# A change to a kernel

A Trainium2 kernel in Tile. Each change is traced through the code before it is run; then its result is given, and at the end why.

## The inputs

From the reference program:

~~~python
D_MODEL = 1024
BATCH = 1
SEQ = 512
DEPTH = 1
GRID_W = 64
CTX_LEN = 256
D_CONV = 1024
CONV_WIDTH = 31
N_HEADS = 8
QK_NOPE = 128
QK_ROPE = 64
V_DIM = 128
Q_LORA = 384
KV_LORA = 256
ROPE_THETA = 10000.0
Q_BLOCK = 128
ATTN_SCALE = (QK_NOPE + QK_ROPE) ** -0.5
D_FF = ((8 * D_MODEL // 3 + 255) // 256) * 256
EPS = 1e-6
_OFF_Q = 2 * D_CONV
_OFF_KV = _OFF_Q + Q_LORA
_OFF_KR = _OFF_KV + KV_LORA
_OFF_GATE = _OFF_KR + QK_ROPE
D_IN = _OFF_GATE + 2 * D_MODEL
kernel_name = "hybrid_conformer_mla_dit_block"
_first_inputs = setup_inputs
_narrow_inputs = setup_inputs
~~~

The reference program's inputs, by name, type and shape:

~~~text
x: float32 [1, 512, 1024]
c: float32 [1, 1024]
ctx: float32 [1, 256, 1024]
c_ctx: float32 [1024]
w_mod: float32 [1, 1024, 6144]
b_mod: float32 [1, 6144]
g_mix: float32 [1, 1024]
g_ffn: float32 [1, 1024]
w_in: float32 [1, 1024, 4800]
g_q: float32 [1, 384]
g_kv: float32 [1, 256]
w_uq: float32 [1, 384, 1536]
w_ukv: float32 [1, 256, 2048]
w_o_mla: float32 [1, 1024, 1024]
w_dw: float32 [1, 31, 1024]
b_dw: float32 [1, 1024]
ln_g: float32 [1, 1024]
ln_b: float32 [1, 1024]
w_pw: float32 [1, 1024, 1024]
w_out: float32 [1, 1024, 1024]
w_13: float32 [1, 1024, 5632]
w_2: float32 [1, 2816, 1024]
g_final: float32 [1024]
~~~

## The kernel

This version passes the check below.

~~~python
import itertools
from contextlib import ExitStack, contextmanager
import numpy as np
import concourse.bass as bass
import concourse.tile as tile
from concourse import mybir
from concourse._compat import with_exitstack
F32 = mybir.dt.float32
F32R = mybir.dt.float32r
AF = mybir.ActivationFunctionType
ALU = mybir.AluOpType
AX = mybir.AxisListType
ET = mybir.EngineType
PSUM = bass.MemoryType.PSUM
P = 128
D = 1024
KD = D // P
S = 512
C = 256
H = 8
TAPS = 31
PAD = TAPS // 2
FF = 2816
KF = FF // P
EPS = 1e-6
TAPS_LATER = 3000
WB = 512
W_BUFS = 6
CONV1 = 18
WK_AT = (0, 4)
MODS = (3, 3, 3)
MCOLS = (2, 4, 7)
POOL_TILES = (0, 2, 4)
CTX_LATER = 150
PE_KC = (2, 2, 2, 2, 2, 2, 2, 2)
WARM = (34, 9, 3)
SCALE = (128 + 64) ** -0.5
VEC = {}
_off = 0
for _n, _w in (("c", 8), ("cc", 8), ("b_mod", 48), ("g_mix", 8), ("g_ffn", 8), ("g_q", 3), ("g_kv", 2),
               ("b_dw", 8), ("ln_g", 8), ("ln_b", 8), ("g_final", 8), ("w_dw", 8 * TAPS)):
    VEC[_n] = (_off, _off + _w)
    _off += _w
NVEC = _off
@with_exitstack
def block_kernel(ctx: ExitStack, tc: tile.TileContext, I, out):
    nc = tc.nc
    pe, act, dve, pool, sp = nc.tensor, nc.scalar, nc.vector, nc.gpsimd, nc.sync
    cp = ctx.enter_context(tc.tile_pool(name="cp", bufs=1))
    wp = ctx.enter_context(tc.tile_pool(name="wp", bufs=3))
    ap = ctx.enter_context(tc.tile_pool(name="ap", bufs=61))
    tp = ctx.enter_context(tc.tile_pool(name="tp", bufs=3))
    sm = ctx.enter_context(tc.tile_pool(name="sm", bufs=4))
    bp = ctx.enter_context(tc.tile_pool(name="bp", bufs=4))
    pp = ctx.enter_context(tc.tile_pool(name="pp", bufs=1, space=PSUM))
    count = [0]
    def nm(s):
        count[0] += 1
        return f"{s}{count[0]}"
    @contextmanager
    def later(offset):
        tc.cur_priority += offset
        yield
        tc.cur_priority -= offset
    def slot(dt=F32, n=512):
        return ap.tile([P, n], dt, tag="act", name=nm("a"))
    def temp(n=512, dt=F32):
        return tp.tile([P, n], dt, tag="tmp", name=nm("t"))
    def small(n, tag="sm"):
        return sm.tile([P, n], F32, tag=f"{tag}{n}", name=nm("s"))
    def pair():
        return (bp.tile([P, 512], F32R, tag="ph", name=nm("ph"), bufs=3),
                bp.tile([P, 512], F32R, tag="pl", name=nm("pl"), bufs=3))
    def split_scaled(src, hi, lo):
        act.activation(hi, src, AF.Copy, scale=SCALE)
        dve.scalar_tensor_tensor(out=lo, in0=src, scalar=SCALE, in1=hi.bitcast(F32), op0=ALU.mult, op1=ALU.subtract)
    def split(src, hi, lo):
        act.copy(hi, src)
        dve.tensor_tensor(out=lo, in0=src, in1=hi.bitcast(F32), op=ALU.subtract)
    def load_w(src, n=1024):
        raw = wp.tile([P, n], F32, tag="wr", name=nm("wr"))
        sp.dma_start(out=raw, in_=src)
        return raw
    def w_slots(n):
        return tuple([wp.tile([P, WB], F32R, tag=t, name=nm(t), bufs=W_BUFS)[:, 0:min(WB, n - a)] for a in range(0, n, WB)]
                     for t in ("wh", "wl"))
    def wc(tiles, o, n=P):
        return tiles[o // WB][:, o % WB:o % WB + n]
    def w_hi(w, raw):
        for i, h in enumerate(w[0]):
            act.copy(h, raw[:, i * WB:i * WB + h.shape[-1]])
    def w_lo(w, raw):
        for i, (h, l) in enumerate(zip(*w)):
            dve.tensor_tensor(out=l, in0=raw[:, i * WB:i * WB + h.shape[-1]], in1=h.bitcast(F32), op=ALU.subtract)
    def split_w(raw, n=1024):
        w = w_slots(n)
        w_hi(w, raw)
        w_lo(w, raw)
        return w
    def wtile(src, n=1024):
        return split_w(load_w(src, n), n)
    def mm3(ps, wh, wl, ah, al, first, last):
        pe.matmul(ps, lhsT=wh, rhs=ah, start=first, stop=False)
        pe.matmul(ps, lhsT=wh, rhs=al, start=False, stop=False)
        pe.matmul(ps, lhsT=wl, rhs=ah, start=False, stop=last)
    def gemm(ps, w, acts, sl=slice(None)):
        wh, wl = w
        n = len(acts)
        for k, (ah, al) in enumerate(acts):
            mm3(ps, wc(wh, k * P), wc(wl, k * P), ah[:, sl], al[:, sl], k == 0, k == n - 1)
    vec = cp.tile([P, NVEC], F32, name="vec")
    sp.dma_start(out=vec, in_=I["vec"])
    cst = cp.tile([P, 768], F32, name="cst")
    rope_t, ident, stackm = cst[:, 0:512], cst[:, 512:640], cst[:, 640:768]
    def v(name, i=None, n=1):
        a, b = VEC[name]
        return vec[:, a:b] if i is None else vec[:, a + i:a + i + n]
    ones = cp.tile([P, P], F32, name="ones")
    dve.memset(ones, 1.0)
    mhalf = cp.tile([P, 4], F32, name="mhalf")
    dve.memset(mhalf, -0.5)
    mean_m = cp.tile([P, P], F32, name="mean_m")
    dve.memset(mean_m, 1.0 / D)
    sc = cp.tile([P, 16], F32, name="sc")
    act.activation(sc, vec[:, 0:16], AF.Silu)
    bm1 = cp.tile([P, 16], F32, name="bm1")
    dve.tensor_scalar(out=bm1[:, 0:8], in0=v("b_mod", 8, 8), scalar1=1.0, scalar2=None, op0=ALU.add)
    dve.tensor_scalar(out=bm1[:, 8:16], in0=v("b_mod", 32, 8), scalar1=1.0, scalar2=None, op0=ALU.add)
    wdw = cp.tile([P, KD * TAPS], F32, name="wdw")
    dve.tensor_scalar(out=wdw, in0=v("w_dw"), scalar1=0.5, scalar2=None, op0=ALU.mult)
    modc = cp.tile([P, 32], F32, name="modc")
    def rstd_cols(ps, n, nb):
        var = small(nb, "var")
        dve.tensor_scalar(out=var, in0=ps, scalar1=1.0 / n, scalar2=EPS, op0=ALU.mult, op1=ALU.add)
        r = small(nb, "rst")
        pool.tensor_tensor(out=r, in0=var, in1=mhalf[:, 0:nb], op=ALU.pow)
        return r
    def spread(r, nb, psp):
        dg = temp(nb * P)
        dve.tensor_tensor(
            out=dg.rearrange("p (b j) -> p b j", b=nb),
            in0=ident.unsqueeze(1).to_broadcast([P, nb, P]),
            in1=r.unsqueeze(2).to_broadcast([P, nb, P]), op=ALU.mult)
        bc = psp(nb * P)
        pe.matmul(bc, lhsT=ones, rhs=dg, start=True, stop=True)
        return bc
    def colsum(ps, sq, nb, first, last):
        for b in range(nb):
            pe.matmul(ps[:, b:b + 1], lhsT=sq[:, b * P:(b + 1) * P], rhs=ones[:, 0:1],
                      start=first and b == 0, stop=last and b == nb - 1)
    def ps_x(n=512):
        return pp.tile([P, 512], F32, tag="x", name=nm("px"), bufs=4)[:, 0:n]
    def ps_s():
        return pp.tile([P, 1024], F32, tag="s", name=nm("ps"), bufs=2)
    hx = [(slot(F32R), slot(F32R)) for _ in range(KD)]
    def wide():
        return bp.tile([P, 768], F32, tag="p", name=nm("p"))
    def mod_steps(c, after, acc):
        acc += [slot(), slot()]
        for kc in range(8):
            for e in range(2):
                md = wide()[:, 0:512]
                dve.tensor_copy(out=md[:, 0:1], in_=after[:, 0:1])
                sp.dma_start(out=md, in_=I["w_mod25"][c, kc, :, e * 512:e * 512 + 512])
                if kc:
                    dve.scalar_tensor_tensor(out=acc[e], in0=md, scalar=sc[:, kc:kc + 1], in1=acc[e], op0=ALU.mult, op1=ALU.add)
                else:
                    dve.tensor_scalar(out=acc[e], in0=md, scalar1=sc[:, kc:kc + 1], scalar2=None, op0=ALU.mult)
                yield
    def mod_chunk(c, after):
        acc = []
        pump(mod_steps(c, after, acc), 99)
        return acc
    def mod_cols(c, acc):
        ps = ps_x(8)
        for i in range(8):
            pe.matmul(ps[:, i:i + 1], lhsT=acc[i // 4][:, (i % 4) * P:(i % 4 + 1) * P], rhs=ones[:, 0:1], start=True, stop=True)
        col = modc[:, c * 8:c * 8 + 8]
        dve.tensor_tensor(out=col, in0=ps, in1=bm1[:, 8:16] if c == 2 else v("b_mod", 16 + c * 8, 8), op=ALU.add)
        if c == 0:
            dve.tensor_scalar(out=col, in0=col, scalar1=0.5, scalar2=None, op0=ALU.mult)
        elif c == 2:
            dve.tensor_tensor(out=col, in0=col, in1=v("g_ffn", 0, 8), op=ALU.mult)
    xs, mods, wq, hcs, mcs = [], [], [], [], []
    def load_mod(k):
        t = [slot() for _ in range(4)]
        for j in range(4):
            sp.dma_start(out=t[j], in_=I["w_mod01"][k, :, 2 * j:2 * j + 2, :])
        mods.append(t)
        t = wide()
        sp.dma_start(out=t, in_=I["w_q"][k])
        wq.append(t)
    ab = (ps_s(), ps_s())
    accx = [ab[j // 2][:, (j % 2) * 512:(j % 2) * 512 + 512] for j in range(4)] + [ps_x(), ps_x()]
    tiny = ps_x
    def token_rstd(srcs, n):
        nb = n // P
        ssq = slot(n=n)
        for k in range(KD):
            sq = ssq if k == 0 else temp(n)
            act.activation(sq, srcs[k], AF.Square)
            if k:
                dve.tensor_tensor(out=ssq, in0=ssq, in1=sq, op=ALU.add)
        st = tiny(nb)
        colsum(st, ssq, nb, True, True)
        bc = spread(rstd_cols(st, D, nb), nb, tiny)
        r = slot(n=n)
        act.copy(r, bc)
        return r
    def modulated(src, bc, ss, hi, lo, n):
        t = temp(n)
        dve.scalar_tensor_tensor(out=t, in0=src, scalar=ss[:, 1:2], in1=bc, op0=ALU.mult, op1=ALU.mult)
        act.activation(hi, t, AF.Identity, bias=ss[:, 0:1])
        dve.scalar_tensor_tensor(out=lo, in0=t, scalar=ss[:, 0:1], in1=hi.bitcast(F32), op0=ALU.add, op1=ALU.subtract)
    def slab(k, kc):
        return mods[k][kc // 2][:, (kc % 2) * 256:(kc % 2) * 256 + 256]
    gm, sss = [], {}
    def gemv(k, a, b):
        if a == 0:
            gm.append(bp.tile([P, 512], F32, tag="ph", name=nm("gm"), bufs=3)[:, 0:256] if PE_KC[k] < 8 else None)
        for kc in range(a, min(b, 8 - PE_KC[k])):
            if kc == 0:
                dve.tensor_scalar(out=gm[k], in0=slab(k, kc), scalar1=sc[:, kc:kc + 1], scalar2=None, op0=ALU.mult)
            else:
                dve.scalar_tensor_tensor(out=gm[k], in0=slab(k, kc), scalar=sc[:, kc:kc + 1],
                                         in1=gm[k], op0=ALU.mult, op1=ALU.add)
    def mod_sum(k, m=None, n=0):
        ps = tiny(2)
        for j in range(2):
            ops = [(slab(k, kc), sc[:, kc:kc + 1]) for kc in range(8 - n, 8)]
            if m is not None:
                ops.append((m, ones[:, 0:1]))
            for i, (l, r) in enumerate(ops):
                pe.matmul(ps[:, j:j + 1], lhsT=l[:, j * P:(j + 1) * P], rhs=r, start=i == 0, stop=i == len(ops) - 1)
        return ps
    def warm(n):
        ps = tiny(P)
        for _ in range(n):
            pe.matmul(ps, lhsT=ones, rhs=ones, start=True, stop=True)
    def shift_scale(k, ps):
        ss = small(2, "ss")
        dve.tensor_scalar(out=ss[:, 0:1], in0=ps[:, 0:1], scalar1=v("b_mod", k), scalar2=None, op0=ALU.add)
        dve.tensor_scalar(out=ss[:, 1:2], in0=ps[:, 1:2], scalar1=bm1[:, k:k + 1], scalar2=v("g_mix", k),
                          op0=ALU.add, op1=ALU.mult)
        return ss
    def ctx_scale(k, a, b):
        for kc in range(a, b):
            act.activation(slab(k, kc), slab(k, kc), AF.Copy, scale=sc[:, 8 + kc:9 + kc])
    def ctx_sum(k):
        md = mods[k]
        for i, j in ((0, 1), (2, 3), (0, 2)):
            pool.tensor_tensor(out=md[i], in0=md[i], in1=md[j], op=ALU.add)
        if k % 2 == 0:
            mcs.append(slot())
        pool.tensor_tensor(out=mcs[-1][:, k % 2 * 256:k % 2 * 256 + 256], in0=md[0][:, 0:256], in1=md[0][:, 256:512], op=ALU.add)
    kva, qa, kvac, cw = [], [], [], []
    conv, o_t = [None] * KD, [None] * H
    def mm_steps(ps, w, acts):
        wh, wl = w
        n = len(acts)
        for k, (ah, al) in enumerate(acts):
            a_, b_ = wc(wh, k * P), wc(wl, k * P)
            for i, (l, r) in enumerate(((a_, ah), (a_, al), (b_, ah))):
                pe.matmul(ps, lhsT=l, rhs=r, start=k == 0 and i == 0, stop=k == n - 1 and i == 2)
                yield
    def conv_steps(i, wg=None, wa=None):
        u = bp.tile([P, S + 2 * PAD], F32, tag="u", name=nm("u"), bufs=4)
        yield u
        ps = ps_x()
        yield from mm_steps(ps, wg or wtile(I["w_in"][3 + KD + i]), hx)
        sg = temp()
        act.activation(sg, ps, AF.Tanh, scale=0.5)
        ps = ps_x()
        yield from mm_steps(ps, wa or wtile(I["w_in"][3 + i]), hx)
        pool.memset(u[:, 0:PAD], 0.0)
        pool.memset(u[:, PAD + S:], 0.0)
        dve.scalar_tensor_tensor(out=u[:, PAD:PAD + S], in0=sg, scalar=1.0, in1=ps, op0=ALU.add, op1=ALU.mult)
    def pump(it, n):
        for _ in range(n):
            if next(it, it) is it:
                break
    def conv_gemm(i):
        it = conv_steps(i)
        u = next(it)
        pump(it, 99)
        return u
    def conv_taps(i, u):
        a = slot()
        conv[i] = a
        for j in range(TAPS):
            wcol = wdw[:, i * TAPS + j:i * TAPS + j + 1]
            if j == 0:
                (pool if i in POOL_TILES else dve).tensor_scalar(
                    out=a, in0=u[:, 0:S], scalar1=wcol, scalar2=v("b_dw", i), op0=ALU.mult, op1=ALU.add)
            elif i in POOL_TILES:
                t = bp.tile([P, S], F32, tag="tap", name=nm("tap"), bufs=1)
                pool.tensor_tensor(out=t, in0=u[:, j:j + S], in1=wcol.to_broadcast([P, S]), op=ALU.mult)
                pool.tensor_tensor(out=a, in0=a, in1=t, op=ALU.add)
            else:
                dve.scalar_tensor_tensor(out=a, in0=u[:, j:j + S], scalar=wcol, in1=a, op0=ALU.mult, op1=ALU.add)
    def evac(ps, n=512):
        h, l = slot(F32R), slot(F32R)
        split(ps, h, l)
        return h, l
    vt = {}
    def prep_v(wh, wl, g):
        tiles = []
        for j in range(3):
            ps = ps_x()
            for b in range(2):
                tb = 2 * j + b
                for k in range(2):
                    ah, al = kva[k] if tb < 4 else kvac[k]
                    o = (tb if tb < 4 else tb - 4) * P
                    dst = ps[:, b * 256:(b + 1) * 256]
                    rh, rl = wc(wh, k * 256, 256), wc(wl, k * 256, 256)
                    pe.matmul(dst, lhsT=ah[:, o:o + P], rhs=rh, start=k == 0, stop=False)
                    pe.matmul(dst, lhsT=ah[:, o:o + P], rhs=rl, start=False, stop=False)
                    pe.matmul(dst, lhsT=al[:, o:o + P], rhs=rh, start=False, stop=k == 1)
            tiles.append(evac(ps))
        vt[g] = tiles
    kt = {}
    def prep_kx(wh, wl):
        ps = ps_x()
        for k in range(2):
            o = 768 + k * P
            mm3(ps, wc(wh, o), wc(wl, o), kva[k][0], kva[k][1], k == 0, k == 1)
        return evac(ps)
    def prep_kc(wh, wl, h, kx):
        ps = ps_x(C)
        for k in range(2):
            o = 768 + k * P
            mm3(ps, wc(wh, o), wc(wl, o), kvac[k][0], kvac[k][1], k == 0, k == 1)
        kc = slot(F32R)
        split(ps, kc[:, 0:C], kc[:, C:2 * C])
        kt[h] = (kx, (kc[:, 0:C], kc[:, C:2 * C]))
    qt = {}
    def prep_q(wh, wl, h):
        ps = ps_x()
        for k in range(3):
            o = k * 256 + P
            mm3(ps, wc(wh, o), wc(wl, o), qa[k][0], qa[k][1], k == 0, k == 2)
        t = temp()
        dve.tensor_tensor(out=t, in0=ps, in1=rope_t, op=ALU.mult)
        ps = ps_x()
        for k in range(3):
            o = k * 256
            mm3(ps, wc(wh, o), wc(wl, o), qa[k][0], qa[k][1], k == 0, k == 2)
        qn = slot(F32R), slot(F32R)
        split_scaled(ps, *qn)
        ps = ps_x()
        pe.matmul(ps, lhsT=stackm, rhs=t, start=True, stop=True)
        qs = slot(F32R)
        act.activation(qs, ps, AF.Copy, scale=SCALE)
        dve.scalar_tensor_tensor(out=qs[64:128, :], in0=ps[64:128, :], scalar=SCALE, in1=qs[64:128, :].bitcast(F32),
                                 op0=ALU.mult, op1=ALU.subtract)
        qt[h] = (qn, qs)
    def prep(h):
        w = wtile(I["w_uq"][h])
        prep_q(*w, h)
        prep_kc(*w, h, prep_kx(*w))
        if h % 2 == 0:
            prep_v(*wtile(I["w_uv"][h // 2], 512), h // 2)
    def scores(h, qb):
        (qh, ql), qs = qt[h]
        (kxh, kxl), (kch, kcl) = kt[h]
        s = ps_s()
        q0 = qb * P
        for i, (l, rx_, rc_) in enumerate((
                (qh, kxh, kch), (qh, kxl, kcl), (ql, kxh, kch),
                (qs, krh, krc[:, 0:C]), (qs, krl, krc[:, C:2 * C]))):
            pe.matmul(s[:, 0:512], lhsT=l[:, q0:q0 + P], rhs=rx_, start=i == 0, stop=i == 4)
            pe.matmul(s[:, 512:768], lhsT=l[:, q0:q0 + P], rhs=rc_, start=i == 0, stop=i == 4)
        nmx = small(1, "nmx")
        dve.reduce_max(nmx, s[:, 0:768], axis=AX.X, negate=True)
        p = wide()
        den = small(1, "den")
        act.activation(p, s[:, 0:768], AF.Exp, bias=nmx, accum_out=den)
        r = small(1, "r")
        dve.reciprocal(r, den)
        act.activation(p, p, AF.Copy, scale=r)
        return p
    def attend(h, ps_):
        g, e = h // 2, h % 2
        po = ps_x()
        for kb in range(6):
            pt = ps_x()
            for qb in range(4):
                pe.transpose(pt[:, qb * P:(qb + 1) * P], ps_[qb][:, kb * P:(kb + 1) * P], ident)
            ph, pl = pair()
            split(pt, ph, pl)
            vh, vl = vt[g][kb // 2]
            o = (kb % 2) * 256 + e * P
            mm3(po, vh[:, o:o + P], vl[:, o:o + P], ph, pl, kb == 0, kb == 5)
        a = slot()
        act.copy(a, po)
        o_t[h] = a
    def conv_tile(i):
        u = conv_gemm(i)
        with later(TAPS_LATER):
            conv_taps(i, u)
    def gate_w(i, after=None):
        raw = wp.tile([P, D], F32, tag="wr", name=nm("wr"))
        if after is not None:
            act.copy(raw[:, 0:1], after[:, 0:1])
        sp.dma_start(out=raw, in_=I["w_in"][i])
        return split_w(raw)
    def gate(i, after=None, w=None):
        w = w or gate_w(i, after)
        ps = ps_x()
        gemm(ps, w, hx)
        t = slot()
        act.activation(t, ps, AF.Tanh, scale=0.5)
        return t
    sg_mla = [None] * KD
    def gate_mla(i, after=None, w=None):
        sg_mla[i] = gate(19 + KD + i, after, w)
    with tc.manual_schedule(engines={ET.PE, ET.DVE, ET.Activation, ET.Pool, ET.SP}):
        for k in range(KD):
            t = slot()
            sp.dma_start(out=t, in_=I["xT"][:, k, :])
            xs.append(t)
        load_mod(0)
        sp.dma_start(out=cst, in_=I["cst"])
        load_mod(1)
        load_mod(2)
        load_mod(3)
        ssq = slot()
        for k in range(KD):
            sq = ssq if k == 0 else temp()
            act.activation(sq, xs[k], AF.Square)
            if k:
                dve.tensor_tensor(out=ssq, in0=ssq, in1=sq, op=ALU.add)
        warm(WARM[0])
        st = tiny(4)
        colsum(st, ssq, 4, True, True)
        warm(WARM[1])
        w = w_slots(768)
        w_hi(w, wq[0])
        gemv(0, 0, 2)
        r = rstd_cols(st, D, 4)
        gemv(0, 2, 5)
        bc = spread(r, 4, tiny)
        gemv(0, 5, 8)
        rx = slot()
        act.copy(rx, bc)
        ps = mod_sum(0, gm[0], PE_KC[0])
        warm(WARM[2])
        w_lo(w, wq[0])
        for k in range(KD):
            nxt = k + 1 < KD
            if k + 4 < KD:
                load_mod(k + 4)
            if k == 1:
                cs = [slot() for _ in range(4)]
                for j in range(4):
                    sp.dma_start(out=cs[j], in_=I["ctxT"][:, j, :])
                ctxs = [cs[i // 2][:, (i % 2) * C:(i % 2) * C + C] for i in range(KD)]
            if k == 4:
                load_c = [load_w(I["w_in"][3 + o]) for o in (KD, 0, KD + 1, 1)]
            ctx_scale(k, 0, 3)
            if nxt:
                gemv(k + 1, 0, 3)
                w2 = w_slots(768)
                w_hi(w2, wq[k + 1])
            ss = shift_scale(k, ps)
            hh, hl = hx[k]
            t = temp()
            dve.scalar_tensor_tensor(out=t, in0=xs[k], scalar=ss[:, 1:2], in1=rx, op0=ALU.mult, op1=ALU.mult)
            act.activation(hh, t, AF.Identity, bias=ss[:, 0:1])
            if nxt:
                gemv(k + 1, 3, 5)
            dve.scalar_tensor_tensor(out=hl, in0=t, scalar=ss[:, 0:1], in1=hh.bitcast(F32), op0=ALU.add, op1=ALU.subtract)
            if nxt:
                gemv(k + 1, 5, 8)
                w_lo(w2, wq[k + 1])
            if k >= KD - 2:
                cw.append(split_w(load_c[k - KD + 2]))
            ctx_scale(k, 3, 8)
            ctx_sum(k)
            for j in range(6):
                pe.matmul(accx[j], lhsT=wc(w[0], j * P), rhs=hh, start=k == 0, stop=False)
            if nxt:
                ps = mod_sum(k + 1, gm[k + 1], PE_KC[k + 1])
            for j in range(6):
                pe.matmul(accx[j], lhsT=wc(w[1], j * P), rhs=hh, start=False, stop=False)
            for j in range(6):
                pe.matmul(accx[j], lhsT=wc(w[0], j * P), rhs=hl, start=False, stop=k == KD - 1)
            if nxt:
                w = w2
        def squares(srcs, n):
            o = []
            for p_ in srcs:
                sq = slot(n=n)
                act.activation(sq, p_, AF.Square)
                o.append(sq)
            return o
        def added(o):
            for sq in o[1:]:
                dve.tensor_tensor(out=o[0], in0=o[0], in1=sq, op=ALU.add)
            return o[0]
        def sums(ssq, n):
            st = tiny(n // P)
            colsum(st, ssq, n // P, True, True)
            return st
        def diag(r, n):
            dg = slot(n=n)
            dve.tensor_tensor(
                out=dg.rearrange("p (b j) -> p b j", b=n // P),
                in0=ident.unsqueeze(1).to_broadcast([P, n // P, P]),
                in1=r.unsqueeze(2).to_broadcast([P, n // P, P]), op=ALU.mult)
            return dg
        def bcast(dg, n):
            bc = tiny(n)
            pe.matmul(bc, lhsT=ones, rhs=dg, start=True, stop=True)
            o = slot(n=n)
            act.copy(o, bc)
            return o
        def latent_t(srcs, g, bc, dst, n):
            ts = []
            for i, s_ in enumerate(srcs):
                t = slot(n=n)
                dve.scalar_tensor_tensor(out=t, in0=s_, scalar=v(g, i), in1=bc, op0=ALU.mult, op1=ALU.mult)
                act.copy(dst[i][0], t)
                ts.append(t)
            return ts
        def latent_lo(ts, dst):
            for i, t in enumerate(ts):
                dve.tensor_tensor(out=dst[i][1], in0=t, in1=dst[i][0].bitcast(F32), op=ALU.subtract)
        for n_, lst in ((2, kva), (3, qa)):
            for _ in range(n_):
                lst.append((slot(F32R), slot(F32R)))
        krh, krl = slot(F32R), slot(F32R)
        krc = slot(F32R)
        for _ in range(2):
            h_ = slot(F32R)
            kvac.append((h_[:, 0:C], h_[:, C:2 * C]))
        def ctx_mods(a, b):
            for k in range(a, b):
                m = mcs[k // 2][:, k % 2 * 256:k % 2 * 256 + 256]
                for j in range(2):
                    pe.matmul(pm[:, j * 8 + k:j * 8 + k + 1], lhsT=m[:, j * P:(j + 1) * P], rhs=ones[:, 0:1], start=True, stop=True)
        misc = tiny()
        st_kv, st_q, st_c, st_c2, pm = misc[:, 0:4], misc[:, 4:8], misc[:, 8:10], misc[:, 10:12], misc[:, 16:32]
        steps = conv_steps(0, cw[0], cw[1])
        u0 = next(steps)
        pump(steps, 5)
        tk = slot()
        dve.tensor_tensor(out=tk, in0=accx[4], in1=rope_t, op=ALU.mult)
        pk = accx[4]
        pe.matmul(pk, lhsT=stackm, rhs=tk, start=True, stop=True)
        kq = squares(accx[2:4], S)
        qq = squares([accx[5], accx[0], accx[1]], S)
        q2 = slot()
        act.copy(q2, accx[5])
        act.copy(krh, pk)
        cw += [w_slots(D)]
        w_hi(cw[2], load_c[2])
        cq = squares(ctxs, C)
        colsum(st_kv, added(kq), 4, True, True)
        r_kv = rstd_cols(st_kv, 256, 4)
        pump(steps, 6)
        colsum(st_q, added(qq), 4, True, True)
        dve.tensor_tensor(out=krl, in0=pk, in1=krh.bitcast(F32), op=ALU.subtract)
        dg_kv = diag(r_kv, S)
        r_q = rstd_cols(st_q, 384, 4)
        for sq in cq[1:]:
            pool.tensor_tensor(out=cq[0], in0=cq[0], in1=sq, op=ALU.add)
        pump(steps, 8)
        bc_kv = bcast(dg_kv, S)
        dg_q = diag(r_q, S)
        pump(steps, 5)
        w_lo(cw[2], load_c[2])
        latent_lo(latent_t(accx[2:4], "g_kv", bc_kv, kva, S), kva)
        bc_q = bcast(dg_q, S)
        ctx_mods(0, 4)
        pump(steps, 5)
        ctx_mods(4, 8)
        load_w8 = [load_w(I["w_in"][1]), load_w(I["w_in"][2]), load_w(I["w_uq"][0]), load_w(I["w_in"][0]),
                   load_w(I["w_uv"][0], 512)]
        tq = latent_t([accx[0], accx[1], q2], "g_q", bc_q, qa, S)
        pump(steps, 2)
        colsum(st_c, cq[0], 2, True, True)
        r_c = rstd_cols(st_c, D, 2)
        ssc = small(16, "ssc")
        dve.tensor_tensor(out=ssc[:, 0:8], in0=pm[:, 0:8], in1=v("b_mod", 0, 8), op=ALU.add)
        dve.tensor_tensor(out=ssc[:, 8:16], in0=pm[:, 8:16], in1=bm1[:, 0:8], op=ALU.add)
        dve.tensor_tensor(out=ssc[:, 8:16], in0=ssc[:, 8:16], in1=v("g_mix", 0, 8), op=ALU.mult)
        dg_c = diag(r_c, C)
        latent_lo(tq, qa)
        cw += [split_w(load_c[3])]
        pump(steps, 10)
        rc = bcast(dg_c, C)
        pump(steps, 99)
        steps = conv_steps(1, cw[2], cw[3])
        u1 = next(steps)
        pump(steps, 24)
        ts, wk = [], []
        for k in range(KD + 1):
            if k < KD:
                t = temp(C)
                dve.scalar_tensor_tensor(out=t, in0=ctxs[k], scalar=ssc[:, 8 + k:9 + k], in1=rc, op0=ALU.mult, op1=ALU.mult)
                hc = slot(F32R)
                hcs.append((hc[:, 0:C], hc[:, C:2 * C]))
                act.activation(hcs[k][0], t, AF.Identity, bias=ssc[:, k:k + 1])
                ts.append(t)
            if k:
                dve.scalar_tensor_tensor(out=hcs[k - 1][1], in0=ts[k - 1], scalar=ssc[:, k - 1:k], in1=hcs[k - 1][0].bitcast(F32),
                                         op0=ALU.add, op1=ALU.subtract)
            if k in WK_AT:
                wk.append(split_w(load_w8[len(wk)]))
        pump(steps, CONV1)
        pkv = ps_x()
        for j in range(2):
            gemm(pkv[:, j * C:(j + 1) * C], wk[j], hcs)
        wu = split_w(load_w8[2])
        kq = squares([pkv[:, 0:C], pkv[:, C:2 * C]], C)
        pump(steps, 5)
        colsum(st_c2, added(kq), 2, True, True)
        r_c2 = rstd_cols(st_c2, 256, 2)
        wkr = split_w(load_w8[3])
        dg_c = diag(r_c2, C)
        pump(steps, 99)
        prep_q(*wu, 0)
        bc_c = bcast(dg_c, C)
        pkr = ps_x(C)
        gemm(pkr, wkr, hcs)
        latent_lo(latent_t([pkv[:, 0:C], pkv[:, C:2 * C]], "g_kv", bc_c, kvac, C), kvac)
        wv = split_w(load_w8[4], 512)
        kx = prep_kx(*wu)
        split(pkr, krc[:, 0:C], krc[:, C:2 * C])
        prep_kc(*wu, 0, kx)
        prep_v(*wv, 0)
    with later(TAPS_LATER):
        conv_taps(0, u0)
        conv_taps(1, u1)
    for h in range(H):
        pr = [scores(h, qb) for qb in range(4)]
        if h < 6:
            conv_tile(h + 2)
        if h + 1 < H:
            prep(h + 1)
        if h == 6:
            gate_mla(0, o_t[4])
        if h == 7:
            gate_mla(1, o_t[5])
            gate_mla(2, o_t[5])
        attend(h, pr)
    for i in range(3, KD):
        gate_mla(i, o_t[6])
    if True:
        maccs = [[], [], []]
        mods_it = itertools.chain(*(mod_steps(i, o_t[7], maccs[i]) for i in range(3)))
        tot = slot()
        for i in range(1, KD):
            dve.tensor_tensor(out=tot, in0=conv[0] if i == 1 else tot, in1=conv[i], op=ALU.add)
        sg_conv = [gate(19 + i, o_t[6]) for i in range(2)]
        mean = ps_x()
        pe.matmul(mean, lhsT=mean_m, rhs=tot, start=True, stop=True)
        ssq = slot()
        for i in range(KD):
            dve.tensor_tensor(out=conv[i], in0=conv[i], in1=mean, op=ALU.subtract)
            sq = temp() if i else ssq
            act.activation(sq, conv[i], AF.Square)
            if i:
                dve.tensor_tensor(out=ssq, in0=ssq, in1=sq, op=ALU.add)
        for i in range(2, 7):
            sg_conv.append(gate(19 + i, o_t[6]))
            pump(mods_it, MODS[0])
        st = ps_x(4)
        colsum(st, ssq, 4, True, True)
        sg_conv.append(gate(19 + 7, o_t[6]))
        oa = []
        for h in range(H):
            a, b = slot(F32R), slot(F32R)
            split(o_t[h], a, b)
            oa.append((a, b))
        bc = spread(rstd_cols(st, D, 4), 4, ps_x)
        yc = []
        for i in range(KD):
            dve.tensor_tensor(out=conv[i], in0=conv[i], in1=bc, op=ALU.mult)
            t = temp()
            act.activation(t, conv[i], AF.Silu, bias=v("ln_b", i), scale=v("ln_g", i))
            a, b = slot(F32R), slot(F32R)
            split(t, a, b)
            yc.append((a, b))
        m1 = []
        for i in range(KD):
            w = wtile(I["w_o"][i])
            ps = ps_x()
            gemm(ps, w, oa)
            dve.scalar_tensor_tensor(out=sg_mla[i], in0=sg_mla[i], scalar=1.0, in1=ps, op0=ALU.add, op1=ALU.mult)
            m1.append(sg_mla[i])
            pump(mods_it, MODS[1])
        mg = []
        for i in range(KD):
            w = wtile(I["w_pw"][i])
            ps = ps_x()
            gemm(ps, w, yc)
            t = sg_conv[i]
            dve.scalar_tensor_tensor(out=t, in0=t, scalar=1.0, in1=ps, op0=ALU.add, op1=ALU.mult)
            dve.tensor_tensor(out=t, in0=t, in1=m1[i], op=ALU.add)
            a, b = slot(F32R), slot(F32R)
            split(t, a, b)
            mg.append((a, b))
            pump(mods_it, MODS[2])
            if i in MCOLS:
                mod_cols(MCOLS.index(i), maccs[MCOLS.index(i)])
        HALF = (slice(0, 256), slice(256, 512))
        x2 = []
        sq2 = slot()
        ssqs = [sq2[:, 0:256], sq2[:, 256:512]]
        def out_tile(i, ps, sl, hf):
            dve.scalar_tensor_tensor(out=x2[i][:, sl], in0=ps, scalar=modc[:, i:i + 1], in1=x2[i][:, sl], op0=ALU.mult, op1=ALU.add)
            for q in hf:
                sq = temp(256)
                act.activation(sq, x2[i][:, HALF[q]], AF.Square)
                if i == 0:
                    dve.tensor_copy(out=ssqs[q], in_=sq)
                else:
                    dve.tensor_tensor(out=ssqs[q], in0=ssqs[q], in1=sq, op=ALU.add)
        for i in range(KD):
            t = slot() if i < 5 else bp.tile([P, S + 2 * PAD], F32, tag="u", name=nm("x2"), bufs=4)[:, 0:S]
            act.copy(t[:, 0:1], m1[0][:, 0:1])
            sp.dma_start(out=t, in_=I["xT"][:, i, :])
            x2.append(t)
        last = []
        for i in range(KD):
            w = wtile(I["w_out"][i])
            if i < 6:
                ps = ps_x()
                gemm(ps, w, mg)
                out_tile(i, ps, slice(0, 512), (0, 1))
            else:
                last.append((i, w))
        hx2 = [(slot(F32R), slot(F32R)) for _ in range(KD)]
        def norm2(q, st):
            sl = HALF[q]
            bc = spread(rstd_cols(st, D, 2), 2, ps_x)
            for k in range(KD):
                t = temp(256)
                sh, gs = modc[:, 8 + k:9 + k], modc[:, 16 + k:17 + k]
                dve.scalar_tensor_tensor(out=t, in0=x2[k][:, sl], scalar=gs, in1=bc, op0=ALU.mult, op1=ALU.mult)
                hh, hl = hx2[k]
                act.activation(hh[:, sl], t, AF.Identity, bias=sh)
                dve.scalar_tensor_tensor(out=hl[:, sl], in0=t, scalar=sh, in1=hh[:, sl].bitcast(F32), op0=ALU.add, op1=ALU.subtract)
        def last_tile(j, q):
            i, w = last[j]
            ps = ps_x(256)
            gemm(ps, w, mg, HALF[q])
            out_tile(i, ps, HALF[q], (q,))
        def row_sums(q):
            st = ps_x(2)
            colsum(st, ssqs[q], 2, True, True)
            return st
        last_tile(0, 0)
        last_tile(1, 0)
        last_tile(0, 1)
        st = row_sums(0)
        last_tile(1, 1)
        norm2(0, st)
        gt = []
        def glu(pa, pb):
            a = temp()
            act.activation(a, pa, AF.Silu)
            t = temp()
            dve.tensor_tensor(out=t, in0=pb, in1=a, op=ALU.mult)
            h, l = pair() if len(gt) >= KF - 3 else (slot(F32R), slot(F32R))
            split(t, h, l)
            gt.append((h, l))
        w = [wtile(I["w_13"][0]), wtile(I["w_13"][KF])]
        ps = ps_s()
        pab = [ps[:, 0:512], ps[:, 512:1024]]
        for q in range(2):
            for k in range(KD):
                for j in range(2):
                    mm3(pab[j][:, HALF[q]], wc(w[j][0], k * P), wc(w[j][1], k * P),
                        hx2[k][0][:, HALF[q]], hx2[k][1][:, HALF[q]], k == 0, k == KD - 1)
                if q == 0 and k == 2:
                    st = row_sums(1)
                if q == 0 and k == 6:
                    norm2(1, st)
        glu(*pab)
        for j in range(1, KF):
            ps = ps_s()
            pab = [ps[:, 0:512], ps[:, 512:1024]]
            for e, o in enumerate((j, KF + j)):
                w = wtile(I["w_13"][o])
                gemm(pab[e], w, hx2)
            glu(*pab)
            if j == 4:
                macc = mod_chunk(3, x2[0])
            if j == 14:
                mod_cols(3, macc)
        sq2 = slot()
        ssqs = [sq2[:, 0:256], sq2[:, 256:512]]
        PARTS = ((0, 8), (8, 16), (16, 22))
        def ff_tile(i, ps, sl, hf):
            dve.scalar_tensor_tensor(out=x2[i][:, sl], in0=ps, scalar=modc[:, 24 + i:25 + i], in1=x2[i][:, sl], op0=ALU.mult, op1=ALU.add)
            for q in hf:
                sq = temp(256)
                act.activation(sq, x2[i][:, HALF[q]], AF.Square)
                if i == 0:
                    dve.tensor_copy(out=ssqs[q], in_=sq)
                else:
                    dve.tensor_tensor(out=ssqs[q], in0=ssqs[q], in1=sq, op=ALU.add)
        def final(q):
            sl = HALF[q]
            st = ps_x(2)
            colsum(st, ssqs[q], 2, True, True)
            bc = spread(rstd_cols(st, D, 2), 2, ps_x)
            for k in range(KD):
                t = slot(n=256)
                dve.scalar_tensor_tensor(out=t, in0=x2[k][:, sl], scalar=v("g_final", k), in1=bc, op0=ALU.mult, op1=ALU.mult)
                sp.dma_start(out=out[k, :, sl], in_=t)
        def w_2(i):
            return [wtile(I["w_2"][i, :, a * P:b * P], (b - a) * P) for a, b in PARTS]
        def w2_gemm(ps, ws, sl, hooks={}):
            for (a, b), (wh, wl) in zip(PARTS, ws):
                for k in range(a, b):
                    if k in hooks:
                        hooks[k]()
                    o = (k - a) * P
                    mm3(ps, wc(wh, o), wc(wl, o), gt[k][0][:, sl], gt[k][1][:, sl], k == 0, k == KF - 1)
        for i in range(KD - 1):
            ps = ps_x()
            w2_gemm(ps, w_2(i), slice(0, 512))
            ff_tile(i, ps, slice(0, 512), (0, 1))
        ws = w_2(KD - 1)
        i = KD - 1
        st, dg, xg = [None, None], [None, None], [slot() for _ in range(KD)]
        def f_part(q):
            st[q] = ps_x(2)
            colsum(st[q], ssqs[q], 2, True, False)
        def f_sum(q, sq):
            colsum(st[q], sq, 2, False, True)
            r = rstd_cols(st[q], D, 2)
            dg[q] = temp(256)
            dve.tensor_tensor(
                out=dg[q].rearrange("p (b j) -> p b j", b=2),
                in0=ident.unsqueeze(1).to_broadcast([P, 2, P]),
                in1=r.unsqueeze(2).to_broadcast([P, 2, P]), op=ALU.mult)
        def f_out(q):
            sl = HALF[q]
            bc = ps_x(256)
            pe.matmul(bc, lhsT=ones, rhs=dg[q], start=True, stop=True)
            for k in range(0, KD, 2):
                t = slot()
                for e in range(2):
                    dve.tensor_tensor(out=t[:, HALF[e]], in0=xg[k + e][:, sl], in1=bc, op=ALU.mult)
                if k < KD - 2:
                    sp.dma_start(out=out[k:k + 2, :, sl].rearrange("k p s -> p k s"), in_=t.rearrange("p (k s) -> p k s", k=2))
                else:
                    for e in range(2):
                        sp.dma_start(out=out[k + e, :, sl], in_=t[:, HALF[e]])
        def f_tile(ps, q):
            sl = HALF[q]
            dve.scalar_tensor_tensor(out=x2[i][:, sl], in0=ps, scalar=modc[:, 24 + i:25 + i], in1=x2[i][:, sl], op0=ALU.mult, op1=ALU.add)
            sq = temp(256)
            act.activation(sq, x2[i][:, sl], AF.Square)
            act.activation(xg[i][:, sl], x2[i][:, sl], AF.Copy, scale=v("g_final", i))
            return sq
        with tc.manual_schedule(engines={ET.PE, ET.DVE, ET.Activation, ET.Pool}):
            ps = ps_x(256)
            w2_gemm(ps, ws, HALF[0])
            sq = f_tile(ps, 0)
            for k in range(KD - 1):
                act.activation(xg[k], x2[k], AF.Copy, scale=v("g_final", k))
            ps = ps_x(256)
            w2_gemm(ps, ws, HALF[1], {1: lambda: f_part(0), 4: lambda: f_sum(0, sq), 11: lambda: f_out(0), 18: lambda: f_part(1)})
            f_sum(1, f_tile(ps, 1))
            f_out(1)
def _rope_consts():
    f32 = np.float32
    t = np.arange(S)
    inv = (f32(10000.0) ** (-np.arange(0, 32, 2, dtype=f32) / f32(32))).astype(f32)
    tab = np.zeros((P, 768), f32)
    for r in range(64):
        pos = (t // 64 if r < 32 else t % 64).astype(f32)
        ang = (pos * inv[r % 16]).astype(f32)
        tab[r, :S] = np.cos(ang)
        tab[64 + r, :S] = -np.sin(ang) if r % 32 < 16 else np.sin(ang)
    tab[:, 512:640] = np.eye(P, dtype=f32)
    i = np.arange(P)
    tab[:, 640:768] = (i[:, None] % 64 == i[None, :] % 64).astype(f32)
    return tab
def _cols(a):
    a = np.asarray(a).reshape(-1, P)
    return a.T
def _tiles(w):
    k, n = w.shape
    return np.ascontiguousarray(w.reshape(k // P, P, n // P, P).transpose(2, 1, 0, 3)).reshape(n // P, P, k)
def _layout(i):
    i = {n: np.asarray(a) for n, a in i.items()}
    swap = np.arange(64).reshape(2, 2, 16)[:, ::-1].reshape(64)
    w_in = i["w_in"][0]
    a, g, q, kv, kr, gc, gm = np.split(w_in, [1024, 2048, 2432, 2688, 2752, 3776], axis=1)
    krs = np.concatenate([kr, kr[:, swap]], axis=1)
    w_q = np.concatenate([q[:, :256], kv, krs, q[:, 256:]], axis=1)
    uq = i["w_uq"][0].reshape(3, P, H, 192)
    uq = np.concatenate([uq, uq[..., 128 + swap]], axis=-1)
    ukv = i["w_ukv"][0].reshape(2, P, H, 2, P)
    uq = uq.transpose(2, 1, 0, 3).reshape(H, P, 768)
    uk = ukv[:, :, :, 0].transpose(2, 1, 0, 3).reshape(H, P, 256)
    mod = i["w_mod"][0].reshape(KD, P, 6, KD, P)
    o = {
        "xT": i["x"][0].T.reshape(KD, P, S).transpose(1, 0, 2),
        "ctxT": i["ctx"][0].T.reshape(4, 2, P, C).transpose(2, 0, 1, 3).reshape(P, 4, 2 * C),
        "cst": _rope_consts(),
        "vec": np.concatenate([
            _cols(i["c"]), _cols(i["c_ctx"]), _cols(i["b_mod"]), _cols(i["g_mix"]), _cols(i["g_ffn"]),
            _cols(i["g_q"]), _cols(i["g_kv"]), _cols(i["b_dw"]), _cols(i["ln_g"]), _cols(i["ln_b"]),
            _cols(i["g_final"]),
            i["w_dw"][0].reshape(TAPS, KD, P).transpose(2, 1, 0).reshape(P, KD * TAPS)], axis=1),
        "w_mod01": mod[:, :, 0:2].transpose(3, 1, 0, 2, 4).reshape(KD, P, KD, 256),
        "w_mod25": mod[:, :, 2:6].transpose(2, 0, 1, 3, 4).reshape(4, KD, P, D),
        "w_q": w_q.reshape(KD, P, 768),
        "w_in": _tiles(np.concatenate([kr, kr, kv, a, g, gc, gm], axis=1)),
        "w_uq": np.concatenate([uq, uk], axis=2),
        "w_uv": ukv[:, :, :, 1].reshape(2, P, 4, 256).transpose(2, 1, 0, 3).reshape(4, P, 512),
        "w_o": _tiles(i["w_o_mla"][0]),
        "w_pw": _tiles(i["w_pw"][0]),
        "w_out": _tiles(i["w_out"][0]),
        "w_13": _tiles(i["w_13"][0]),
        "w_2": _tiles(i["w_2"][0]),
    }
    return {n: np.ascontiguousarray(x) for n, x in o.items()}
SHAPES = {
    "xT": (P, KD, S), "ctxT": (P, 4, 2 * C), "cst": (P, 768), "vec": (P, NVEC),
    "w_mod01": (KD, P, KD, 256), "w_mod25": (4, KD, P, D), "w_q": (KD, P, 768), "w_in": (35, P, D),
    "w_uq": (H, P, D), "w_uv": (4, P, 512), "w_o": (KD, P, D), "w_pw": (KD, P, D), "w_out": (KD, P, D),
    "w_13": (2 * KF, P, D), "w_2": (KD, P, FF),
}
def program():
    import concourse.bacc as bacc
    nc = bacc.Bacc("TRN2", target_bir_lowering=False, num_devices=1)
    ins = {n: nc.dram_tensor(f"in_{n}_dram", s, F32, kind="ExternalInput").ap() for n, s in SHAPES.items()}
    out = nc.dram_tensor("out_0_dram", (KD, P, S), F32, kind="ExternalOutput").ap()
    with tile.TileContext(nc) as tc:
        block_kernel(tc, ins, out)
    return nc
def kernel(**inputs):
    from concourse.bass_utils import run_bass_kernel_spmd
    arrays = {f"in_{n}_dram": a for n, a in _layout(inputs).items()}
    r = run_bass_kernel_spmd(program(), [arrays], core_ids=[0])
    got = r.results[0]["out_0_dram"]
    return np.ascontiguousarray(got.reshape(D, S).T).reshape(1, S, D)
~~~

## The check

Each version is built for the chip and then run in the instruction-level simulator with its race detector on. The run must end, and the outputs must be finite and agree with the reference within bounds. A version can fail by a data race, a semaphore race, a deadlock, NaN or inf, wrong values, a read of memory that it has not written, or a refusal by the build. The simulator fills memory that was never written with NaN and refuses most reads of bytes that still belong to an earlier tile. Tile gives a tile its slot at its first write; tiles of one tag take their slots in the order in which the code first writes them, while other ready work may be reordered; a deadlock over slots is found when the kernel is built.

## Change 1, to the kernel above

~~~diff
--- before.py
+++ after.py
@@ -25,6 +25,8 @@
 EPS = 1e-6
 TAPS_LATER = 3000
 WB = 512
+NB0 = 2
+NB1 = 7
 W_BUFS = 6
 CONV1 = 18
 WK_AT = (0, 4)
@@ -89,9 +91,9 @@
     def w_hi(w, raw):
         for i, h in enumerate(w[0]):
             act.copy(h, raw[:, i * WB:i * WB + h.shape[-1]])
-    def w_lo(w, raw):
+    def w_lo(w, raw, eng=None):
         for i, (h, l) in enumerate(zip(*w)):
-            dve.tensor_tensor(out=l, in0=raw[:, i * WB:i * WB + h.shape[-1]], in1=h.bitcast(F32), op=ALU.subtract)
+            (eng or dve).tensor_tensor(out=l, in0=raw[:, i * WB:i * WB + h.shape[-1]], in1=h.bitcast(F32), op=ALU.subtract)
     def split_w(raw, n=1024):
         w = w_slots(n)
         w_hi(w, raw)
@@ -573,9 +575,9 @@
         w_lo(cw[2], load_c[2])
         latent_lo(latent_t(accx[2:4], "g_kv", bc_kv, kva, S), kva)
         bc_q = bcast(dg_q, S)
-        ctx_mods(0, 4)
-        pump(steps, 5)
-        ctx_mods(4, 8)
+        for k in range(0, KD, 2):
+            ctx_mods(k, k + 2)
+            pump(steps, 3)
         load_w8 = [load_w(I["w_in"][1]), load_w(I["w_in"][2]), load_w(I["w_uq"][0]), load_w(I["w_in"][0]),
                    load_w(I["w_uv"][0], 512)]
         tq = latent_t([accx[0], accx[1], q2], "g_q", bc_q, qa, S)
@@ -724,41 +726,12 @@
             act.copy(t[:, 0:1], m1[0][:, 0:1])
             sp.dma_start(out=t, in_=I["xT"][:, i, :])
             x2.append(t)
-        last = []
-        for i in range(KD):
-            w = wtile(I["w_out"][i])
-            if i < 6:
-                ps = ps_x()
-                gemm(ps, w, mg)
-                out_tile(i, ps, slice(0, 512), (0, 1))
-            else:
-                last.append((i, w))
+        for i in range(5):
+            ps = ps_x()
+            gemm(ps, wtile(I["w_out"][i]), mg)
+            out_tile(i, ps, slice(0, 512), (0, 1))
+        wo = {i: wtile(I["w_out"][i]) for i in (5, 6, 7)}
         hx2 = [(slot(F32R), slot(F32R)) for _ in range(KD)]
-        def norm2(q, st):
-            sl = HALF[q]
-            bc = spread(rstd_cols(st, D, 2), 2, ps_x)
-            for k in range(KD):
-                t = temp(256)
-                sh, gs = modc[:, 8 + k:9 + k], modc[:, 16 + k:17 + k]
-                dve.scalar_tensor_tensor(out=t, in0=x2[k][:, sl], scalar=gs, in1=bc, op0=ALU.mult, op1=ALU.mult)
-                hh, hl = hx2[k]
-                act.activation(hh[:, sl], t, AF.Identity, bias=sh)
-                dve.scalar_tensor_tensor(out=hl[:, sl], in0=t, scalar=sh, in1=hh[:, sl].bitcast(F32), op0=ALU.add, op1=ALU.subtract)
-        def last_tile(j, q):
-            i, w = last[j]
-            ps = ps_x(256)
-            gemm(ps, w, mg, HALF[q])
-            out_tile(i, ps, HALF[q], (q,))
-        def row_sums(q):
-            st = ps_x(2)
-            colsum(st, ssqs[q], 2, True, True)
-            return st
-        last_tile(0, 0)
-        last_tile(1, 0)
-        last_tile(0, 1)
-        st = row_sums(0)
-        last_tile(1, 1)
-        norm2(0, st)
         gt = []
         def glu(pa, pb):
             a = temp()
@@ -768,20 +741,104 @@
             h, l = pair() if len(gt) >= KF - 3 else (slot(F32R), slot(F32R))
             split(t, h, l)
             gt.append((h, l))
-        w = [wtile(I["w_13"][0]), wtile(I["w_13"][KF])]
-        ps = ps_s()
-        pab = [ps[:, 0:512], ps[:, 512:1024]]
-        for q in range(2):
+        def half(i, q, hooks={}):
+            ps = ps_x(256)
+            wh, wl = wo[i]
+            for k in range(KD):
+                if k in hooks:
+                    hooks[k]()
+                mm3(ps, wc(wh, k * P), wc(wl, k * P), mg[k][0][:, HALF[q]], mg[k][1][:, HALF[q]], k == 0, k == KD - 1)
+            return ps
+        def half_out(i, q, ps):
+            sl = HALF[q]
+            dve.scalar_tensor_tensor(out=x2[i][:, sl], in0=ps, scalar=modc[:, i:i + 1], in1=x2[i][:, sl], op0=ALU.mult, op1=ALU.add)
+            sq = temp(256)
+            act.activation(sq, x2[i][:, sl], AF.Square)
+            if i < 7:
+                dve.tensor_tensor(out=ssqs[q], in0=ssqs[q], in1=sq, op=ALU.add)
+            return sq
+        st, bcs, dgs, sq7 = [None, None], [None, None], [None, None], [None, None]
+        def n_part(q):
+            st[q] = ps_x(2)
+            colsum(st[q], ssqs[q], 2, True, False)
+        def n_sum(q):
+            colsum(st[q], sq7[q], 2, False, True)
+        def n_diag(q, r):
+            dgs[q] = temp(256)
+            dve.tensor_tensor(
+                out=dgs[q].rearrange("p (b j) -> p b j", b=2),
+                in0=ident.unsqueeze(1).to_broadcast([P, 2, P]),
+                in1=r.unsqueeze(2).to_broadcast([P, 2, P]), op=ALU.mult)
+        def n_bcast(q):
+            bcs[q] = ps_x(256)
+            pe.matmul(bcs[q], lhsT=ones, rhs=dgs[q], start=True, stop=True)
+        pend = []
+        def n_lo():
+            if pend:
+                q, k, t = pend.pop()
+                hh, hl = hx2[k]
+                dve.scalar_tensor_tensor(out=hl[:, HALF[q]], in0=t, scalar=modc[:, 8 + k:9 + k], in1=hh[:, HALF[q]].bitcast(F32),
+                                         op0=ALU.add, op1=ALU.subtract)
+        def n_hx(q, *ks):
+            sl = HALF[q]
+            for k in ks:
+                t = temp(256)
+                dve.scalar_tensor_tensor(out=t, in0=x2[k][:, sl], scalar=modc[:, 16 + k:17 + k], in1=bcs[q], op0=ALU.mult, op1=ALU.mult)
+                act.activation(hx2[k][0][:, sl], t, AF.Identity, bias=modc[:, 8 + k:9 + k])
+                n_lo()
+                pend.append((q, k, t))
+        def mm_half(ps, w, k, q):
+            mm3(ps[:, HALF[q]], wc(w[0], k * P), wc(w[1], k * P), hx2[k][0][:, HALF[q]], hx2[k][1][:, HALF[q]], k == 0, k == KD - 1)
+        raw = [load_w(I["w_13"][j]) for j in (0, KF, 1)]
+        w13 = [w_slots(D) for _ in range(3)]
+        with tc.manual_schedule(engines={ET.PE, ET.DVE, ET.Activation, ET.Pool}):
+            half_out(5, 0, half(5, 0))
+            half_out(6, 0, half(6, 0))
+            ps = half(7, 0, {6: lambda: n_part(0)})
+            sq7[0] = half_out(7, 0, ps)
+            ps = half(5, 1, {4: lambda: n_sum(0)})
+            r = rstd_cols(st[0], D, 2)
+            n_diag(0, r)
+            half_out(5, 1, ps)
+            w_hi(w13[0], raw[0])
+            w_lo(w13[0], raw[0], pool)
+            ps = half(6, 1, {NB0: lambda: n_bcast(0)})
+            n_hx(0, 0, 1)
+            half_out(6, 1, ps)
+            w_hi(w13[1], raw[1])
+            w_lo(w13[1], raw[1], pool)
+            n_hx(0, 2, 3)
+            ps = half(7, 1, {6: lambda: n_part(1)})
+            sq7[1] = half_out(7, 1, ps)
+            n_hx(0, 4, 5)
+            pa = ps_s()
+            pb = ps_s()
+            for k in range(KD):
+                if k == 4:
+                    n_sum(1)
+                    r = rstd_cols(st[1], D, 2)
+                    w_hi(w13[2], raw[2])
+                    w_lo(w13[2], raw[2], pool)
+                    n_hx(0, 6, 7)
+                    n_diag(1, r)
+                    n_lo()
+                if k == NB1:
+                    n_bcast(1)
+                for j in range(2):
+                    mm_half(pa[:, j * 512:j * 512 + 512], w13[j], k, 0)
+            n_hx(1, *range(KD))
+            n_lo()
+            for k in range(KD):
+                mm_half(pb, w13[2], k, 0)
             for k in range(KD):
                 for j in range(2):
-                    mm3(pab[j][:, HALF[q]], wc(w[j][0], k * P), wc(w[j][1], k * P),
-                        hx2[k][0][:, HALF[q]], hx2[k][1][:, HALF[q]], k == 0, k == KD - 1)
-                if q == 0 and k == 2:
-                    st = row_sums(1)
-                if q == 0 and k == 6:
-                    norm2(1, st)
-        glu(*pab)
-        for j in range(1, KF):
+                    mm_half(pa[:, j * 512:j * 512 + 512], w13[j], k, 1)
+            for k in range(KD):
+                mm_half(pb, w13[2], k, 1)
+        glu(pa[:, 0:512], pa[:, 512:1024])
+        gemm(pb[:, 512:1024], wtile(I["w_13"][KF + 1]), hx2)
+        glu(pb[:, 0:512], pb[:, 512:1024])
+        for j in range(2, KF):
             ps = ps_s()
             pab = [ps[:, 0:512], ps[:, 512:1024]]
             for e, o in enumerate((j, KF + j)):
~~~

### Trace

1. The diff, hunk by hunk.
 - Constants `NB0 = 2` and `NB1 = 7`: positions of two hooks.
 - `w_lo` gains `eng`; tags `wh`, `wl` and `wr` are touched.
 - Front: `ctx_mods` becomes four calls of two, with `pump(steps, 3)` after each; the `misc` bank and the conv banks are touched.
 - Tail of `w_out`: i = 0..4 stay whole; i = 5 becomes column halves, as 6 and 7 already were. `last`, `norm2`, `last_tile` and `row_sums` go.
 - New helpers, plus a manual block on PE, DVE, Activation and Pool that interleaves the norm with `w_13` tiles 0, KF and 1. Tags `x` (4), `s` (2), `tmp` (3), `wh`/`wl` (6) and `wr` (3). `wtile(I["w_13"][KF + 1])` follows, and the loop starts at 2.

2. Front pumps. After `yield u`, `conv_steps(0, ...)` yields 24 + 24 = 48 times. Pumps before the hunk: 5+6+8+5 = 24. The old sequence went to 29, 31, 41, then 99. The new one goes 27, 30, 33, 36, then 38, 48, then 99. Yield 48 follows the last matmul, and the memsets and gating run in `pump(steps, 99)`, before `steps` is rebound. Nothing is skipped.

3. Do the front slots still turn? Step 25 issues the Tanh and takes a new `ps_x`. Live in tag `x` are `misc`, the old conv bank (released by Tanh) and `bc_q` (released by its `act.copy`). The `accx[4]` and `accx[5]` slots were released by `krl` and by `q2` with its square. Step 25 follows `bc_q` in both versions. `cw[3]` needs the `wh` slots of `cw[0]`, whose last read is step 24. Closed.

4. `misc` holds `pm` and the statistics. Each `ctx_mods` matmul has `start=True`. The Trainium skill's PSUM page says that this clears bits over the bank, not data. Is a group open in that bank? `st_q` was closed with last=True before; `st_c` opens after `ctx_mods(6, 8)`. Each `pm` column is a single matmul. The conv matmuls between them go to another bank. Closed.

5. `w_lo(w13[0], raw[0], pool)`: `pool.tensor_tensor` with raw, h and l all in SBUF, so the PSUM ban does not apply. All three are 4-byte, and both inputs are viewed as F32. The output tile is F32R, a dtype that Pool did not write in the old code. The Trainium skill does not say whether Pool may write float32r. The output is declared F32R as on DVE, so the later matmul sees the same dtype. The subtraction is exact up to the output rounding. This remains a small residual risk of a build refusal, with no line pointing to one.

6. Weight slots. `wo` takes 3 × 2 = 6 `wh` and 6 `wl`, all slots. `w13 = [w_slots(D) ...]` makes six more tiles per tag, but slots come at first write. `w_hi(w13[0])` stands after `half(5, 1)`, the last read of `wo[5]`. `w_hi(w13[1])` stands after `half(6, 1)`, and `w_hi(w13[2])` in the k == 4 block after `half(7, 1)`. Each wait is on an earlier PE instruction. The KF+1 tile reuses slots of `w13`, last read in the q = 1 loops before it. No cycle.

7. Raw slots. Three `load_w` calls fill all three `wr` slots once the `wo` splits, written earlier, have read theirs. The next load waits on Pool's read of `raw[0]`, which precedes it. Closed.

8. Tag `x`, in order of first write: X1 half(5,0), X2 half(6,0), X3 half(7,0), X4 `st[0]`, X5 half(5,1), X6 half(6,1), X7 `bcs[0]`, X8 half(7,1), X9 `st[1]`, X10 `bcs[1]`. X5 needs X1, read by `half_out(5, 0, ...)`. X6 needs X2, read likewise. X7 needs X3, read in `half_out(7, 0, ps)`. X8 needs X4, read by `rstd_cols(st[0], D, 2)`. X9 needs X5, read by `half_out(5, 1, ps)`. X10 needs X6, read by `half_out(6, 1, ps)`. All releasers are earlier in code, and X7 is not needed back before `n_hx(0, 6, 7)`.

9. Tag `tmp`, three slots. T1, T2: squares of 5 and 6. T3 `sq7[0]`, T4 `dgs[0]`, T5 square (5,1), T6 and T7 for hx 0 and 1, T8 square (6,1), T9 and T10 for hx 2 and 3, T11 `sq7[1]`, T12 and T13 for hx 4 and 5, T14 and T15 for hx 6 and 7, T16 `dgs[1]`.
 - Can the delayed `n_lo` choke them? At T7, T6 and T7 are live; T4 was read by `n_bcast(0)`, traced before. T8 needs T5, already added. T9 needs T6, freed by the `n_lo` of k = 1. T10 takes the slot of T8, already read by the add of `half_out(6, 1)`.
 - T11 takes the slot of T7, freed by the `n_lo` of k = 2, T12 needs T9, T13 needs T10: all were read earlier. T14 and T15 take the slots of T11 and T12, freed by `n_sum(1)` on PE just before and by the `n_lo` of k = 5. T16 needs T13, which is freed.
 - T17, first of `n_hx(1, ...)`, needs T14, freed when k = 7 was made; T18 needs T15, freed by the bare `n_lo()`; T19 needs T16, read by `n_bcast(1)` at k == 7. No cycle.

10. Are `hx2` low halves written before PE reads them? For q = 0, k = 3 is finished by the `n_lo` in `n_hx(0, 4, 5)` and k = 4 by the next one. Both stand before the `pa` loop, where k = 0..3 run first. Tiles 5, 6 and 7 are finished inside the k == 4 block, ending in `n_lo()`, before that trip's matmul. For q = 1, `n_hx(1, *range(KD))` and `n_lo()` precede every q = 1 matmul. Low values use the right column: `pend` carries (q, k, t), never more than one entry.

11. Statistics. `ssqs[q]` gets i = 0..4 in `out_tile` and 5, 6 in `half_out`. `n_part(0)` runs inside `half(7, 0)`, after `half_out(6, 0)`; `n_part(1)` runs inside `half(7, 1)`, after both `half_out(5, 1)` and `half_out(6, 1)`. Tile 7 enters through `sq7[q]` in `n_sum`. All eight tiles count once. In `colsum`, only b == 0 of the first call starts; column 1 has a clear bit and is overwritten, and the second call adds to both. No other group uses that bank meanwhile, as the half products have their own banks. Closed.

12. PSUM of `pa` and `pb`: two tiles of two banks each fill tag `s`. In each bank the q = 0 group ends at k = 7 before q = 1 starts. The q = 1 start clears bits only, so the finished left half keeps its data. `pb[:, 512:1024]` is the other bank, written by the later `gemm`. `w13[j]` for j = 0, 1 holds tiles 0 and KF, and `w13[2]` holds tile 1, so the pairs (0, KF) and (1, KF+1) are right.

13. Engine waits in the manual block. DVE's `n_diag(0, r)` waits on Pool's pow, which stands before Pool's first `w_lo`. PE's `n_bcast(0)` waits on that DVE write. For half 1, the pow precedes `w_lo(w13[2], ...)`. `n_hx(1)` waits on `n_bcast(1)` at k == 7, which needs `dgs[1]`. Every wait points backward in code.

14. Leftovers. `norm2`, `row_sums` and `last` have no later use. `gt` reaches 2 + 20 = 22, so the `pair()` condition still takes the last three. `act` peaks as before: x2 5 + hx2 16 + gt 38 + macc 2 = 61 slots, with `sq2` dead after `n_part(1)`. The j == 4 and j == 14 hooks are inside `range(2, KF)`. Each DVE operation has at most one PSUM input.

15. Weighing. The riskiest accesses are the delayed low-half reads of `t` under three `tmp` slots, closed by the `n_lo()` ending the k == 4 block. The only open matter is Pool's F32R output. No fault follows from the traced lines; a pass is forecast.

Verdict before the run: it passes the check (chance of passing: 87 in 100).

### Result

The version passed the check.

## Why change 1 passed

A near version read memory that it had not written, or went out of bounds:

~~~text
RuntimeError: Attempt to read data for sbuf tensor a1381_5946 (id: 1172) accessed memory that's potentially conflicting with
  - a1084_4679 (line 68, id: 903)
~~~

From that version to this one:

~~~diff
--- before.py
+++ after.py
@@ -822,4 +822,5 @@
                     n_hx(0, 6, 7)
                     n_diag(1, r)
+                    n_lo()
                 if k == NB1:
                     n_bcast(1)
~~~

The place that could most easily have broken is the delayed low half of the normalised tiles. `n_hx` writes the high half of tile k, calls `n_lo()` for the tile before it, and leaves tile k in `pend`. After `n_hx(0, 6, 7)` the left low half of tile 7 is therefore still unwritten, while the PE loop's trip k = 7 reads `hx2[k][1][:, HALF[q]]` with q = 0. The bare `n_lo()` after `n_diag(1, r)`, in the k == 4 block, writes it first.

The near version lacks only that line. There the write comes in the first trip of `n_hx(1, *range(KD))`, after the PE read in code order. It is also the first write of the tile `hx2[7][1]`, so at that read the tile owns no bytes. The message fits: a read of `a1381_5946` touched bytes that conflict with `a1084_4679`. That the first is `hx2[7][1]` is likely; the message does not tie the name to a variable.

The deciding rule comes from the code and the stated check: a write must be traced before its read, and the simulator refuses most reads of bytes that still belong to an earlier tile, this matmul's among them. The line that flushes half 1, `n_lo()` after `n_hx(1, *range(KD))`, does the same for its tile 7; its removal was not run.

The trace in hindsight. The forecast was right. Step 10 decided it: it follows `pend` and closes tile 7 with the `n_lo()` that ends the k == 4 block, the line whose absence made the near version fail. Step 15 names the same line, for the three `tmp` slots.

Step 14 is false in "x2 5 + hx2 16 + gt 38 + macc 2 = 61 slots". `macc` is last read at j == 14, when `gt` holds 15 pairs: 5 + 16 + 30 + 2 = 53. With all 38 `gt` slots the sum is 5 + 16 + 38 = 59.

The pass settles that build and simulator accept the Pool subtraction into an F32R tile, left open in step 5. A run on the chip was not made.

To carry over. When a change delays the second half of a paired write by one tile, check that the last pending write is flushed, in code order, before the first matmul that reads it, once for each column half.
